# A change to a kernel

A Trainium2 kernel in raw Bass. Each change is traced through the code before it is run; then its result is given, and at the end why.

## The inputs

From the reference program:

~~~python
D_MODEL = 1024
BATCH = 1
SEQ = 256
DEPTH = 2
POOL_GROUPS = 4
POOL_GROUP_DIM = 64
POOL_WINDOWS = (2, 4, 8, 16)
D_POOL = POOL_GROUPS * POOL_GROUP_DIM
D_CONV = 256
CONV_WIDTH = 31
N_HEADS = 8
N_KV_HEADS = 2
HEAD_DIM = 64
D_ATTN = N_HEADS * HEAD_DIM
D_KV = N_KV_HEADS * HEAD_DIM
IDX_HEADS = 8
IDX_DIM = 64
TOPK_MAX = 256
Q_BLOCK = 128
ROPE_THETA = 10000.0
N_BRANCH = 3
IN_SIZES = (D_POOL, 2 * D_CONV, D_ATTN, D_KV, D_KV, IDX_HEADS * IDX_DIM, IDX_DIM, IDX_HEADS, N_BRANCH * D_MODEL)
D_IN = sum(IN_SIZES)
D_FF = 2816
FFN_CONV_WIDTH = 3
LN_EPS = 1e-5
DEEPNORM_ALPHA = (2 * DEPTH) ** 0.25
DEEPNORM_BETA = (8 * DEPTH) ** -0.25
DEPTH_2 = 4
GRID_W = 64
CTX_LEN = 256
N_MIXERS = 3
MIX_WIDTH = D_MODEL
A_HEADS = 16
A_KV_HEADS = 4
A_GROUP = A_HEADS // A_KV_HEADS
A_IN = A_HEADS * HEAD_DIM + 2 * A_KV_HEADS * HEAD_DIM + MIX_WIDTH
B_HEADS = MIX_WIDTH // HEAD_DIM
WIN_H = 8
WIN_W = 16
B_IN = 3 * B_HEADS * HEAD_DIM + MIX_WIDTH
C_V_DIM = 2 * HEAD_DIM
def setup_inputs(seed=0):
    out = dict(first_inputs(seed))
    for name, value in second_inputs(seed + 1).items():
        if name != "x":
            out[name + "_2"] = value
    return out
def setup_inputs(seed=0):
    import zlib
    import numpy as np
    out = dict(_drawn_inputs(seed))
    spreads = {}
    factors = {'b_in': 5.788,
     'conv_dw_b': 7.286,
     'conv_ln_g': 8.0,
     'conv_ln_b': 8.0,
     'ffn_dw_b': 6.487,
     'norm_g_2': 8.0,
     'ada_b_2': 7.906,
     'a_q_g_2': 8.0,
     'a_k_g_2': 8.0,
     'b_q_g_2': 8.0,
     'b_k_g_2': 8.0,
     'b_rpb_2': 8.0,
     'c_q_g_2': 8.0,
     'c_k_g_2': 8.0,
     'c_lam_q1_2': 64.0,
     'c_lam_k1_2': 64.0,
     'c_lam_q2_2': 7.067,
     'c_lam_k2_2': 8.0,
     'c_subln_g_2': 8.0}
    for name, (base, spread) in spreads.items():
        noise = np.random.default_rng([zlib.crc32(name.encode()), seed]).standard_normal(out[name].shape)
        drawn = base * np.exp(spread * noise) if base else spread * noise
        out[name] = __import__('jax').numpy.asarray(drawn.astype(out[name].dtype))
    for name, factor in factors.items():
        out[name] = (out[name] * factor).astype(out[name].dtype)
    return out
~~~

## The kernel

This version passes the check below. Parts that the changes do not touch are left out, as marked.

~~~python
from contextlib import ExitStack
import math
import concourse.bass as bass
import numpy as np
from concourse import mybir
P = 128
D = 1024
KC = D // P
T = 256
C = 256
N2 = T + C
DEPTH = 2
DEPTH2 = 4
HD = 64
D_IN = 5192
OFF_POOL, OFF_CONV, OFF_Q, OFF_K, OFF_V, OFF_QI, OFF_KI, OFF_WI, OFF_G = 0, 256, 768, 1280, 1408, 1536, 2048, 2112, 2120
TAPS = 31
D_FF = 2816
FC = D_FF // P
NG = 3 * KC
TOPK = 64
ALPHA = (2 * DEPTH) ** 0.25
LN_EPS = 1e-5
# ... lines 24 to 28 left out
RING = 4
SPLITS = 3
ATT_LAG = 15
AHEAD = 2
FILL = [2, 2, 2, 2, 2]
# ... lines 34 to 36 left out
ROPE_ORDER = np.array([s * 32 + b * 16 + f for b in range(2) for s in range(2) for f in range(16)])
# ... lines 38 to 50 left out
    def put(name, w):
        nonlocal at
        out[name] = (at, w)
        at += w
# ... lines 55 to 71 left out
CL, NC_COLS = const_layout()
N_TILES = DEPTH * (5 + 1 + 4 + 2 + 5 + NG + KC + KC + 2 * FC + FC) + DEPTH2 * 24 + sum(
    2 * n_kv_chunks(k) + 3 * KC for k in KINDS)
def tile_plan():
    plan, at = "", {}
    def put(name, l, kinds):
        nonlocal plan
        at[name, l] = len(plan)
        plan += kinds
    def after_norm(i, name, l, kinds):
        nonlocal plan
        plan += kinds[:2] + "RRRR" * FILL[i]
# ... lines 84 to 91 stand in the diff
        put("down", l, "D" * FC)
    put("ln", 2 * DEPTH, "RRRR" * FILL[2 * DEPTH])
    for L, kind in enumerate(KINDS):
# ... lines 95 to 103 left out
PLAN, AT = tile_plan()
SPLIT_NO = np.cumsum([k != "R" for k in PLAN]) - 1
def build_program(nc, wall, consts, pos, x_in, ctx_in, nbias, y_out):
# ... lines 107 to 112 left out
    with ExitStack() as stack:
# ... lines 114 to 136 left out
        gates = arena[:, 4096:10240].rearrange("p (m t) -> p m t", m=NG)
        q1 = arena[:, 10240:11264].rearrange("p (m t) -> p m t", m=4)
        qi1 = arena[:, 11264:12288].rearrange("p (m t) -> p m t", m=4)
        k1 = arena[:, 12288:12544]
        ki1 = arena[:, 12544:12800]
# ... lines 142 to 147 left out
        half = arena[:, 15360:15360 + DEPTH * (4 + NG + 2)].rearrange("p (l n) -> p l n", l=DEPTH)
        cos1 = arena[:, 15872:16128]; sin1 = arena[:, 16128:16384]
# ... lines 150 to 153 left out
        rstd = sb("rstd", [P, N2])
# ... lines 155 to 158 left out
        raw = sb("raw", [P, 2, N2])
# ... lines 160 to 162 left out
        pr = sb("pr", [P, 3, N2])
# ... lines 164 to 168 left out
        zt = sb("zt", [P, 2, N2]); zh = sb("zh", [P, 2, N2]); zs = sb("zs", [P, 2, N2])
# ... lines 170 to 173 left out
        W1 = TAPS - 1 + T
        cpad = r1f[:, 0:2 * W1].rearrange("p (j t) -> p j t", j=2)
        cacc = r1f[:, 576:576 + 2 * T].rearrange("p (j t) -> p j t", j=2)
        upool = r1f[:, 1100:1100 + 2 * (16 + T)].rearrange("p (j t) -> p j t", j=2)
        ypool, yconv, oT1 = d1[:, 0:2, :], d1[:, 2:4, :], d1[:, 4:8, :]
# ... lines 179 to 185 stand in the diff
        fst = d1[:, 0:6, :]
        posi, ki32 = d1[:, 5, :].bitcast(I32), d1[:, 6, :].bitcast(I32)
        NBm = small[:, 0:8]
# ... lines 189 to 202 left out
        sbk = [psum(f"score{i}") for i in range(2)]
        tb = psum("tbank")
        ob = psum("obank")
        st = psum("stat")
        def cc(name, i=0, n=1):
            o, _ = CL[name]
            return cst[:, o + i:o + i + n]
# ... lines 210 to 213 left out
        names = """ss_used pads consts_in pos_in x_in ctx_in bias_in0 bias_in1 bias_in2 bias_in3 out_done
# ... lines 215 to 219 left out
            s_ready s_relu relu_used score_ready s_max exp_done t_ready t_read o_ready o_read oT_ready
            y_evac y_gated merged_ready mix_evac mix_used ff_evac ff_conv ff_tanh ff_ready
            k_sq ss_ready rk_ready q_sq qss_ready qss_read rq_ready z_evac zs_ready gated_ready comb_ready
            oss_ready ors_ready osb_ready osb_full nb_used v_ready k_used lam_sum lam_exp gs_ready yo_evac yo_used st_read""".split()
        S = {n: sem(n) for n in names}
        wslot = [sem(f"wslot{i}") for i in range(RING)]
        slot_used = [sem(f"slot_used{i}") for i in range(RING)]
        def lo_parts(eng, who, last, state):
            while state["lo"] <= min(last, N_TILES - 1):
# ... lines 229 to 234 stand in the diff
                        .then_inc(slot_used[t % RING], 1)
        block = stack.enter_context(nc.Block())
        def units(kind, need_ctx):
            tiles = (0, 1, 2) if need_ctx else (0, 1)
            if kind == "C":
                return [(t, m) for t in tiles for m in range(2)]
            return [(t, hh) for hh in range(2) for t in tiles]
# ... lines 242 to 261 left out
        def up_bank(l, i):
            before = 2 * FILL[0] + l * (17 + NG + 2 * KC + KC + 2 * FILL[1] + 2 * FC + KC + 2 * FILL[2])
            rows = FILL[1 + 2 * l] * (1 if i < 3 else 2)
            return (before + 17 + NG + 2 * KC + KC + rows + i) % 3
        def ada_rows(r):
            return (pr[:, 1:3, :] if r < sum(FILL) else shf)[0:2, r % 2, :]
        def nrm(m):
            return (sbk[0], sbk[1], tb, st)[m % 4][:, (m // 4) * T:(m // 4) * T + T]
        def wait_scores_read(eng, s):
            if s < 0:
                return
# ... lines 273 to 279 stand in the diff
                eng.wait_ge(S["exp_done"], s - 16 * DEPTH + 8 * DEPTH + 1)
        @block.sync
        def _(sp):
# ... lines 283 to 285 left out
            for s in range(RING):
                sp.dma_start(ring[:, s, :, :], wall[s].rearrange("p (k n) -> p k n", k=KC)).then_inc(wslot[s], 16)
            sp.dma_start(x2[:, :, T:N2], ctx_in).then_inc(S["ctx_in"], 16)
            whole = N_TILES // RING
            with sp.Fori(1, whole) as g:
                for s in range(RING):
                    sp.wait_ge(slot_used[s], g)
                    sp.dma_start(ring[:, s, :, :], wall[g * RING + s].rearrange("p (k n) -> p k n", k=KC)).then_inc(wslot[s], 16)
            for t in range(whole * RING, N_TILES):
                sp.wait_ge(slot_used[t % RING], t // RING)
                sp.dma_start(ring[:, t % RING, :, :], wall[t].rearrange("p (k n) -> p k n", k=KC)).then_inc(wslot[t % RING], 16)
# ... lines 297 to 301 left out
        def _(pe):
            n = dict(tile=0, g=0, s=0, t=0, o=0, h=0, ada=0)
            c_vec = sc_c[:, :].rearrange("p (k v) -> p k v", v=2)
            def tile(after=0):
                t = n["tile"] + after
                if PLAN[t] == "R":
                    pe.wait_ge(wslot[t % RING], 16 * (t // RING + 1))
                    return ring[:, t % RING, :, :]
                return split_tile(t)
            def split_tile(t):
                pe.wait_ge(slot_used[t % RING], t // RING + 1)
                q = int(SPLIT_NO[t]) % SPLITS
                return w_hi[:, q, :, :], w_lo[:, q, :, :]
            def tile_done(ins):
                t = n["tile"]
                ins.then_inc(slot_used[t % RING] if PLAN[t] == "R" else S["split_done"], 1)
# ... lines 318 to 322 left out
            def bank():
                g = n["g"]
                if g >= 3:
                    pe.wait_ge(S["bank_read"], g - 2)
# ... lines 327 to 368 left out
            def layer_norm(i, first=None):
# ... lines 370 to 399 left out
                for k, _ in enumerate(chunk(h, T, h_wait, at)):
# ... lines 401 to 404 left out
                for _ in range(FILL[i]):
                    ada_columns()
# ... lines 407 to 413 stand in the diff
                for t in range(2):
                    for k in range(KC):
# ... lines 416 to 418 left out
                for t in range(2):
                    for k in range(KC):
# ... lines 421 to 427 stand in the diff
                    u = i - ATT_LAG
                    if i < 8:
                        if i == 0:
                            pe.wait_ge(S["roped"], l * 10 + 5)
# ... lines 432 to 435 left out
                        bk = sbk[s % 2]
                        pe.matmul(bk[:, 0:P], qi1[a:a + HD, i // 2, 0:P], ki1[a:a + HD, 0:P], start=True, stop=True)
# ... lines 438 to 440 left out
                    if 0 <= u < 8:
                        if u == 0:
                            pe.wait_ge(S["roped"], l * 10 + 10)
# ... lines 444 to 474 left out
                    if i == 8:
                        pe.wait_ge(S["pool_mixed"], l + 1)
                        bd = cw(f"pool_bd{l}").rearrange("p (j n) -> p j n", j=2)
# ... lines 478 to 489 stand in the diff
                        ins.then_inc(S["cvar"], 1)
                pe.wait_ge(S["o_read"], n["o"])
# ... lines 492 to 537 left out
            def block2(L):
# ... lines 539 to 549 left out
                def ones_head(j):
# ... lines 551 to 553 left out
                    pe.matmul(st[:, :], cw("ones_head"), sq[:, j % 2, :], start=True, stop=True).then_inc(S["ss_ready"], 1)
# ... lines 555 to 585 left out
                def scores(c, u):
# ... lines 587 to 590 left out
                    if u == 0:
                        pe.wait_ge(S["roped"], rbase(L) + nk + c + 1)
# ... lines 593 to 695 left out
        def _(act):
            n = dict(tile=0, g=0, step=0, ada=0, row=0, hi=0)
            def seq(ins):
                n["step"] += 1
                ins.then_inc(S["act_step"], 1)
                act.wait_ge(S["act_step"], n["step"])
            def op(tiles=1, at=None):
                n["tile"] += tiles
                if at is not None:
                    act.wait_ge(S["split_done"], int(SPLIT_NO[at]) + 1)
                elif tiles:
                    hi_parts(n["tile"] - 1 + AHEAD)
                    t = n["tile"] - 1
                    if PLAN[t] == "R":
                        act.wait_ge(slot_used[t % RING], t // RING + 1)
                    else:
                        act.wait_ge(S["split_done"], int(SPLIT_NO[t]) + 1)
                n["g"] += 1
                return gb[(n["g"] - 1) % 3]
            def hi_parts(last):
                while n["hi"] <= min(last, N_TILES - 1):
                    t = n["hi"]
                    n["hi"] += 1
                    if PLAN[t] != "R":
                        q = int(SPLIT_NO[t])
                        act.wait_ge(wslot[t % RING], 16 * (t // RING + 1))
                        if q >= SPLITS:
                            act.wait_ge(S["split_done"], q - SPLITS + 1)
                        act.activation(w_hi[:, q % SPLITS, :, :], ring[:, t % RING, :, :], ACT.Copy).then_inc(S["hi_ready"], 1)
            def ada_row_out():
# ... lines 726 to 732 left out
                act.sem_inc(S["bank_read"], 1)
                act.sem_inc(S["ada_row"], 1)
                n["row"] += 1
            def ada_columns_out():
# ... lines 737 to 741 left out
                act.sem_inc(S["bank_read"], 1)
                act.sem_inc(S["ada_evac"], 1)
            def ada_columns_all(rows):
                act.wait_ge(S["bank_read"], n["g"])
                for _ in range(rows):
                    ada_columns_out()
            def layer_norm(i, b_name, first=True):
# ... lines 749 to 752 left out
                for m in range(KC):
                    act.wait_ge(S["centred"], i * KC + m + 1)
                    act.activation(sq8[:, m, :], d1[:, m, :], ACT.Square).then_inc(S["squared"], 1)
                act.wait_ge(S["var_ready"], i + 1)
                seq(act.activation(lnv[:, 0:T], ob[:, 0:T], ACT.Ln, bias=EPC[:, 0:1]))
                act.sem_inc(S["var_read"], 1)
                seq(act.activation(rstd[:, 0:T], lnv[:, 0:T], ACT.Exp, scale=-0.5))
                act.activation(zh[:, 0, 0:T], rstd[:, 0:T], ACT.Square).then_inc(S["rstd_ready"], 1)
                for m in range(KC):
                    act.wait_ge(S["normed"], i * KC + m + 1)
                    if first:
                        act.activation(g_hi[:, m, :], nrm(m), ACT.Identity, bias=cc(b_name, m)).then_inc(S["h_hi_ready"], 1)
                    else:
                        act.activation(x2[:, m, 0:T], d1[:, m, :], ACT.Identity, bias=cc(b_name, m)).then_inc(S["h_full"], 1)
                for _ in range(FILL[i]):
                    ada_row_out()
                if first:
                    act.wait_ge(S["h_ready"], (i + 1) * KC)
                    for m in range(KC):
                        act.activation(x2[:, m, 0:T], nrm(m), ACT.Identity, bias=cc(b_name, m)).then_inc(S["h_full"], 1)
                else:
                    ada_columns_all(FILL[i])
            def block1(l):
# ... lines 776 to 805 stand in the diff
                    act.sem_inc(S["bank_read"], 1)
                act.sem_inc(S["pool_in"], 1)
                plain(f"b_k{l}", 0, 5)
                for j in range(4):
                    plain(f"b_q{l}", j, 6 + j)
# ... lines 811 to 821 stand in the diff
                        act.wait_ge(S["s_max"], U + 1)
                        for t, (a, z) in enumerate(((0, P), (P, 3 * P))):
                            ins = act.activation(pr[:, u % 3, a:z], e1[:, u % 2, a:z], ACT.Exp, bias=NBm[:, 2 * (u % 4) + t:2 * (u % 4) + t + 1],
# ... lines 825 to 827 left out
                    act.activation(gates[:, i, :], b[:, 0:T], ACT.Tanh, bias=half[:, l, 4 + i:5 + i], scale=0.5)\
                        .then_inc(S["bank_read"], 1)
                    if i == 8:
                        act.wait_ge(S["pool_mm"], l + 1)
# ... lines 832 to 848 stand in the diff
                            ins = act.activation(zt[:, j, T:2 * T], cacc[:, j, :], ACT.Identity, bias=half[:, l, 4 + NG + j:5 + NG + j], scale=0.5)
                        ins.then_inc(S["conv_t"], 1)
                for m in range(KC):
# ... lines 852 to 855 left out
                    act.activation(yev[:, m % 2, :], b[:, :], ACT.Copy, scale=0.5).then_inc(S["bank_read"], 1)
# ... lines 857 to 859 left out
                    act.sem_inc(S["bank_read"], 1)
                    act.sem_inc(S["y_evac"], 1)
# ... lines 862 to 865 left out
                early = n["tile"] - 2 - 4 * FILL[1 + 2 * l]
                for j in range(FC):
                    J = l * FC + j
                    for v in range(2):
# ... lines 870 to 873 left out
                        act.activation(fst[:, e, :], b[:, 0:T], ACT.Identity, bias=cc(f"ffn_b{l}", v * FC + j),
                                       scale=cc(f"ffn_w{l}", 3 * (v * FC + j) + 2)).then_inc(S["ff_evac"], 1)
# ... lines 876 to 883 left out
            def ff_tanh(J):
# ... lines 885 to 887 left out
                act.activation(sbk[J % 2][:, 0:T], fst[:, 2 * (J % 3), :], ACT.Tanh, scale=0.5).then_inc(S["ff_tanh"], 1)
            def residual_chunk(l, which, m, tiles):
# ... lines 890 to 894 left out
                act.sem_inc(S["bank_read"], 1)
                act.sem_inc(S["mix_evac"], 1)
            def block2(L):
# ... lines 898 to 903 left out
                for m in range(KC):
# ... lines 905 to 911 left out
                    act.activation(sq[:, m % 4, :], x2[:, m, :], ACT.Square).then_inc(S["x2_sq"], 1)
# ... lines 913 to 915 left out
                act.activation(zh[:, 0, :], rstd[:, :], ACT.Square).then_inc(S["rstd_ready"], 1)
# ... lines 917 to 926 left out
                def evac_qk(R, dst_sq, gain, signal, N):
# ... lines 928 to 931 left out
                    act.activation(raw[:, R % 2, 0:N], b[:, 0:N], ACT.Identity, scale=gain).then_inc(S["raw_ready"], 1)
                    act.wait_ge(S["raw_ready"], R + 1)
                    act.sem_inc(S["bank_read"], 1)
                    act.sem_inc(signal, 1)
                def rk(j):
# ... lines 937 to 939 left out
                    if J >= 2:
                        act.wait_ge(S["roped"], rbase(L) + j - 1 if j >= 2 else rbase(L))
                    seq(act.activation(zt[:, j % 2, :], lnv, ACT.Exp, scale=-0.5))
                    act.activation(zh[:, j % 2, :], zt[:, j % 2, :], ACT.Square).then_inc(S["rk_ready"], 1)
                for j in range(nk):
                    b = op()
                    seq(act.activation(vv[:, :, j * P:(j + 1) * P], b[:, :].rearrange("p (t n) -> p t n", t=4), ACT.Copy))
                    act.sem_inc(S["bank_read"], 1)
                    act.sem_inc(S["v_ready"], 1)
# ... lines 949 to 957 left out
                def evac_z(c):
# ... lines 959 to 964 left out
                    act.sem_inc(S["bank_read"], 1)
                    act.sem_inc(S["z_evac"], 1)
                turned_n = tbase(L)
                def keys(c, u):
# ... lines 969 to 971 left out
                    act.activation(pt[:, (c * NU + u) // 2 % 2, :], tb[:, :], ACT.Copy).then_inc(S["t_read"], 1)
# ... lines 973 to 988 left out
                act.wait_ge(S["roped"], rbase(L) + nk)
# ... lines 990 to 1031 left out
                for m in range(KC):
# ... lines 1033 to 1039 left out
                    act.sem_inc(S["bank_read"], 1)
                    act.sem_inc(S["yo_evac"], 1)
# ... lines 1042 to 1046 left out
            act.activation(th_c[:, :], cw("c"), ACT.Tanh, scale=0.5).then_inc(S["c_tanh"], 1)
# ... lines 1048 to 1053 left out
        def _(dve):
            n = dict(step=0, t=0, o=0, h=0, lo=0)
            def split_to(last):
                lo_parts(dve, "D", last, n)
            def seq(ins):
                n["step"] += 1
                ins.then_inc(S["dve_step"], 1)
                dve.wait_ge(S["dve_step"], n["step"])
            def refine(y, y2, mean_sq, scale, eps, read=None):
                x = zs[:, 0, 0:y.shape[1]]
                ins = dve.tensor_scalar(x, mean_sq, scale, eps, ALU.mult, ALU.add)
                seq(ins)
                if read:
                    dve.sem_inc(S[read], 1)
                seq(dve.scalar_tensor_tensor(y2, y2, -0.5, x, ALU.mult, ALU.mult))
                seq(dve.scalar_tensor_tensor(y, y2, 1.5, y, ALU.add, ALU.mult))
            def layer_norm(i, g_name, b_name=None):
                dve.wait_ge(S["mean_ready"], i + 1)
                for m in range(KC):
                    dve.tensor_tensor(d1[:, m, :], r1[:, m, :], st[:, 0:T], ALU.subtract).then_inc(S["centred"], 1)
# ... lines 1074 to 1084 left out
                for m in range(KC):
                    dve.scalar_tensor_tensor(nrm(m) if b_name else d1[:, m, :], d1[:, m, :], cc(g_name, m), rs, ALU.mult, ALU.mult).then_inc(S["normed"], 1)
# ... lines 1087 to 1091 left out
            def rope_start(R, N, cos, dst):
# ... lines 1093 to 1095 left out
                dve.stream_shuffle(shf[:, R % 2, 0:N], raw[:, R % 2, 0:N], [(i + 16) % 32 for i in range(32)]).then_inc(S["shuffled"], 1)
                seq(dve.tensor_tensor(dst, raw[:, R % 2, 0:N], cos, ALU.mult))
                dve.sem_inc(S["raw_used"], 1)
            def rope_end(R, N, dst, scale=None):
                dve.wait_ge(S["sin_mul"], turned(R) + 1)
                ins = dve.tensor_tensor(dst, dst, rot[:, R % 2, 0:N], ALU.add)
                if scale is not None:
                    seq(ins)
                    ins = dve.tensor_tensor(dst, dst, scale, ALU.mult)
                ins.then_inc(S["roped"], 1)
            def rope(R, N, cos, dst):
                rope_start(R, N, cos, dst)
                rope_end(R, N, dst)
            def block1(l):
# ... lines 1110 to 1131 stand in the diff
                        if i == 0:
                            dve.wait_ge(S["v1_ready"], l + 1)
# ... lines 1134 to 1165 stand in the diff
                                seq(dve.max(M8, score[:, a:z]))
                                seq(dve.match_replace(score[:, a:z], M8, score[:, a:z], TAKEN))
                        seq(dve.tensor_scalar(amask, score, TAKEN / 10, NEG, ALU.is_gt, ALU.mult))
# ... lines 1169 to 1181 left out
                    if 0 <= u - 1 < 8:
# ... lines 1183 to 1187 left out
                        dve.tensor_copy(pt[:, v % 2, 0:384], tb[:, 0:384]).then_inc(S["t_read"], 1)
                        n["t"] += 1
                        dve.wait_ge(S["o_ready"], n["o"] + 1)
                        h = (v // 2) * P + HD * (v % 2)
                        for t in range(2):
# ... lines 1193 to 1207 stand in the diff
                ins.then_inc(S["yconv_ready"], 1)
                for half_ in range(2):
                    dve.wait_ge(S["t_ready"], n["t"] + 1)
                    seq(dve.tensor_copy(oT1[:, 2 * half_:2 * half_ + 2, :], tb[:, :].rearrange("p (c t) -> p c t", c=2)))
                    dve.sem_inc(S["t_read"], 1)
                    n["t"] += 1
                dve.sem_inc(S["oT_ready"], 1)
                for m in range(KC):
                    M = l * KC + m
                    split_to(AT["out", l] + m + AHEAD)
# ... lines 1218 to 1228 left out
                for j in range(FC):
                    J = l * FC + j
                    for v in range(2):
# ... lines 1232 to 1238 left out
                        dve.sem_inc(S["bank_read"], 1)
                        if v == 0:
                            dve.sem_inc(S["ff_conv"], 1)
# ... lines 1242 to 1262 left out
            def block2(L):
# ... lines 1264 to 1268 left out
                bias = cst[:, CL["ada_b"][0] + 24 * L:CL["ada_b"][0] + 24 * L + 24]
# ... lines 1270 to 1277 left out
                for m in range(KC):
                    dve.tensor_tensor(h2[:, m, :], x2[:, m, :], rstd[:, :], ALU.mult).then_inc(S["normed"], 1)
# ... lines 1280 to 1287 left out
                def plain_qk(R, N, dst, scale=None):
# ... lines 1289 to 1294 left out
                    dve.sem_inc(S["roped"], 1)
                    dve.sem_inc(S["raw_used"], 1)
                for j in range(nk):
                    R = rbase(L) + j
# ... lines 1299 to 1315 left out
                def q_rms(c):
                    a = 8 * (c % 2)
                    dve.wait_ge(S["qss_ready"], L * KC + c + 1)
                    dve.tensor_scalar(RQP[:, a:a + NQ // HD], st[:, 0:NQ // HD], HD * EPS, None, ALU.add).then_inc(S["qss_read"], 1)
                def biggest(c, u):
# ... lines 1321 to 1329 left out
                    if kind == "B" and t < 2:
# ... lines 1331 to 1336 left out
                        if t == 1:
                            dve.sem_inc(S["nb_used"], 1)
# ... lines 1339 to 1365 left out
                def group(c, u):
# ... lines 1367 to 1376 left out
                    dve.tensor_copy(pt[:, g % 2, :], tb[:, :]).then_inc(S["t_read"], 1)
                    n["t"] += 1
                def output(c, u):
# ... lines 1380 to 1398 left out
                    if u == NU - 1:
                        dve.sem_inc(S["osb_full" if kind == "C" else "osb_ready"], 1)
                def gate_out(c):
# ... lines 1402 to 1405 left out
                    dve.sem_inc(S["t_read"], 1)
                    dve.sem_inc(S["gated_ready"], 1)
# ... lines 1408 to 1476 left out
            dve.sem_inc(S["rope_args"], 1)
# ... lines 1478 to 1483 left out
            dve.sem_inc(S["lam_sum"], 1)
# ... lines 1485 to 1494 left out
            dve.sem_inc(S["dve_setup"], 1)
# ... lines 1496 to 1502 left out
        def _(pool):
            n = dict(step=0, lo=0)
            def seq(ins):
                n["step"] += 1
                ins.then_inc(S["pool_step"], 1)
                pool.wait_ge(S["pool_step"], n["step"])
            def sin_mul(R, N, sin):
                pool.wait_ge(S["shuffled"], turned(R) + 1)
                if R >= 2:
                    pool.wait_ge(S["roped"], R - 1)
                pool.tensor_tensor(rot[:, R % 2, 0:N], shf[:, R % 2, 0:N], sin, ALU.mult).then_inc(S["sin_mul"], 1)
            def split_to(last):
                lo_parts(pool, "P", last, n)
            def window_sums(l):
# ... lines 1517 to 1522 left out
                for j in range(2):
# ... lines 1524 to 1532 left out
                    else:
                        seq(pool.tensor_tensor(b[:, 3:E], a[:, 3:E], a[:, 1:E - 2], ALU.add))
                        yield
                        seq(pool.tensor_tensor(a[:, 7:E], b[:, 7:E], b[:, 3:E - 4], ALU.add))
                        yield
                        seq(pool.tensor_tensor(pmix[0:HD, 1, :], a[0:HD, 16:E], rc[0:HD, 1, :], ALU.mult))
                        yield
                        seq(pool.tensor_tensor(b[HD:P, 16:E], a[HD:P, 16:E], a[HD:P, 8:E - 8], ALU.add))
                        yield
                        seq(pool.tensor_tensor(pmix[HD:P, 1, :], b[HD:P, 16:E], rc[HD:P, 1, :], ALU.mult))
                        yield
                seq(pool.tensor_tensor(pmix[:, 0, :], pmix[:, 0, :], u[:, 0, 16:E], ALU.subtract))
# ... lines 1545 to 1551 stand in the diff
                pool.tensor_scalar(wi, v1[:, 2 * P:2 * P + 16], (HD * 8) ** -0.5, None, ALU.mult).then_inc(S["v1_ready"], 1)
                sums = window_sums(l)
                for j in range(5, 10):
                    split_to(AT["heads", l] + 12 + j - 5 + AHEAD)
                    sin_mul(10 * l + j, T, sin1)
                    pool.wait_ge(S["sin_mul"], turned(10 * l + j) + 1)
                    next(sums)
                for i in range(NG):
# ... lines 1560 to 1566 stand in the diff
                    pool.wait_ge(S["y_gated"], M + 1)
                    x = zs[:, m % 2, 0:T]
                    seq(pool.tensor_tensor(x, x, zh[:, m % 2, 0:T], ALU.add))
                    seq(pool.tensor_tensor(x, x, zh[:, m % 2, T:2 * T], ALU.add))
                    seq(pool.tensor_copy(m_hi[:, m, :], x))
                    pool.tensor_tensor(m_lo[:, m, :], x, m_hi[:, m, :].bitcast(F), ALU.subtract).then_inc(S["merged_ready"], 1)
                split_to(AT["down", l])
            def block2(L):
# ... lines 1575 to 1604 left out
                def z_side(c):
# ... lines 1606 to 1610 left out
                    pool.tensor_tensor(zs[:, c % 2, 0:NQ], zs[:, c % 2, 0:NQ], zh[:, c % 2, 0:NQ], ALU.add).then_inc(S["zs_ready"], 1)
# ... lines 1612 to 1643 left out
def w_tile(w):
    out = np.zeros((P, KC, P), w.dtype)
    k = w.shape[0] // P
    out[:, :k, :w.shape[1]] = w.reshape(k, P, -1).transpose(1, 0, 2)
    return out.reshape(P, KC * P)
def chunks(v):
    return v.reshape(-1, P).T
def pack_weights(a):
    tiles = []
    ada = [a["ada_w_2"][L][2 * i * P:2 * (i + 1) * P, r * 4 * P:(r + 1) * 4 * P] for L in range(DEPTH2) for r in range(6) for i in range(4)]
    def fill(n):
        for _ in range(n):
            tiles.append(ada.pop(0).reshape(2, P, 4 * P).transpose(1, 0, 2).reshape(P, KC * P))
    q1 = head_cols(PAIRS1, ROPE_ORDER)
# ... lines 1658 to 1672 stand in the diff
        for c in range(4):
            tiles.append(w_tile(w[:, OFF_Q + q1[c]]))
        for i in range(NG):
            tiles.append(w_tile(w[:, OFF_G + i * P:OFF_G + (i + 1) * P]))
        rows = np.concatenate(head_cols(PAIRS1))
        for m in range(KC):
            s = slice(m * P, (m + 1) * P)
            tiles.append(w_tile(np.concatenate([a["w_pool_out"][l][:, s], a["w_conv_out"][l][:, s], a["w_attn_out"][l][rows][:, s]])))
        for m in range(KC):
            tiles.append(w_tile(a["w_o"][l][:, m * P:(m + 1) * P]))
# ... lines 1683 to 1724 left out
def pack_consts(a):
    out = np.zeros((P, NC_COLS), np.float32)
    def put(name, v):
        o, w = CL[name]
        v = np.asarray(v)
        out[:, o:o + w] = v.reshape(v.shape[0], -1) if v.ndim > 1 else np.broadcast_to(v.reshape(P, 1) if v.size == P and w == 1 else v, (P, w))
    put("ident", np.eye(P)); put("ones_d", np.full((P, P), 1 / D)); put("ones_c", np.full((P, P), 1 / 256))
    heads = np.kron(np.eye(2), np.ones((HD, HD)))
# ... lines 1733 to 1738 left out
    for g, win in enumerate((2, 4, 8, 16)):
# ... lines 1740 to 1752 left out
    q1 = head_cols(PAIRS1, ROPE_ORDER)
# ... lines 1754 to 1814 left out
~~~

## The check

Each version is built for the chip and then run in the instruction-level simulator with its race detector on. The run must end, and the outputs must be finite and agree with the reference within bounds. A version can fail by a data race, a semaphore race, a deadlock, NaN or inf, wrong values, a read of memory that it has not written, or a refusal by the build. The simulator fills memory that was never written with NaN and refuses most reads of bytes that still belong to an earlier tile.

## Change 1, to the kernel above

~~~diff
--- before.py
+++ after.py
@@ -84,8 +84,8 @@
         at[name, l] = len(plan) - 2
         plan += kinds[2:]
     for l in range(DEPTH):
-        after_norm(2 * l, "heads", l, "DDDDD" + "R" + "D" * 11)
-        put("gates", l, "P" * NG)
+        after_norm(2 * l, "heads", l, "DD" + "DPDPDPD" + "R" + "PDPDPDP")
+        put("gates", l, "PPDPPDPP" + "P" * (NG - 8))
         put("out", l, "R" * KC)
         put("w_o", l, "D" * KC)
         after_norm(1 + 2 * l, "up", l, "PP" * FC)
@@ -179,7 +179,6 @@
         pmix = zs[:, :, 0:T]
         ptmp = zh[:, :, 0:272]
         score = eb[:, 0, 0:384]; amask = eb[:, 1, 0:384]
-        relu = raw[:, :, 0:384]
         e1 = shf[:, :, 0:384]
         yev = pt
         mev = rot
@@ -229,6 +228,7 @@
                 t = state["lo"]
                 state["lo"] += 1
                 if PLAN[t] == who:
+                    state["split"] = t
                     q = int(SPLIT_NO[t])
                     eng.wait_ge(S["hi_ready"], q + 1)
                     eng.tensor_tensor(w_lo[:, q % SPLITS, :, :], ring[:, t % RING, :, :], w_hi[:, q % SPLITS, :, :].bitcast(F), ALU.subtract)\
@@ -273,7 +273,7 @@
             if s < 16 * DEPTH:
                 l, i = s // 16, s % 16
                 if i < 8:
-                    eng.wait_ge(S["s_relu"], 8 * l + i + 1)
+                    eng.wait_ge(S["relu_used"], 8 * l + i + 1)
                 else:
                     eng.wait_ge(S["exp_done"], 8 * l + i - 8 + 1)
             else:
@@ -407,7 +407,7 @@
             def block1(l):
                 h = lambda k: (g_hi[:, k, :], g_lo[:, k, :])
                 layer_norm(2 * l, True)
-                for _ in range(2):
+                for _ in range(1 + 5):
                     run(chunk(h, T))
                 w, out = tile(), bank()
                 pe.wait_ge(S["h_full"], (2 * l + 1) * KC)
@@ -421,7 +421,7 @@
                         ins = pe.matmul(out[:, 2 * P + 8 * t:2 * P + 8 * t + 8], x2[:, k, t * P:(t + 1) * P], wiw[:, k, :],
                                         start=(k == 0), stop=(k == KC - 1))
                 tile_done(ins)
-                for _ in range(4 + 2 + 5):
+                for _ in range(2 + 5):
                     run(chunk(h, T))
                 for i in range(NG):
                     gate = chunk(h, T)
@@ -478,12 +478,12 @@
                         for j in range(2):
                             ins = pe.matmul(ob[:, j * T:(j + 1) * T], bd[:, j, :], pmix[:, j, :], start=True, stop=True)
                         ins.then_inc(S["pool_mm"], 1)
-                    if i == 9:
+                    if i == 1:
                         pe.wait_ge(S["conv_done"], l + 1)
                         for j in range(2):
                             ins = pe.matmul(st[:, 0:T], cw("ones_c"), cacc[:, j, :], start=(j == 0), stop=(j == 1))
                         ins.then_inc(S["cmean"], 1)
-                    if i == 10:
+                    if i == 3:
                         pe.wait_ge(S["csq"], l + 1)
                         for j in range(2):
                             ins = pe.matmul(st[:, T:2 * T], cw("ones_c"), sq8[:, j, :], start=(j == 0), stop=(j == 1))
@@ -776,30 +776,30 @@
                 layer_norm(2 * l, f"ln2_b{l - 1}" if l else "ln_in_b")
                 early = n["tile"] - 2 - 4 * FILL[2 * l]
                 def plain(name, j, k):
-                    b = op(0, early + k) if k < 2 else op()
+                    b = op()
                     R = 10 * l + k
                     if R >= 2:
                         act.wait_ge(S["raw_used"], R - 1)
                     act.activation(raw[:, R % 2, 0:T], b[:, 0:T], ACT.Identity, bias=cc(name, j)).then_inc(S["raw_ready"], 1)
                     act.wait_ge(S["raw_ready"], R + 1)
                     act.sem_inc(S["bank_read"], 1)
+                for j in range(2):
+                    b = op(0, early) if j == 0 else op()
+                    seq(act.activation(zt[:, j, 0:T], b[:, 0:T], ACT.Identity, bias=half[:, l, 2 * j:2 * j + 1], scale=0.5))
+                    act.sem_inc(S["bank_read"], 1)
+                    if j == 1:
+                        ada_columns_all(FILL[2 * l])
+                    b = op(0, early + 1) if j == 0 else op()
+                    seq(act.activation(zt[:, j, T:2 * T], b[:, 0:T], ACT.Tanh, bias=half[:, l, 2 * j + 1:2 * j + 2], scale=0.5))
+                    act.sem_inc(S["bank_read"], 1)
+                    act.sem_inc(S["conv_ab"], 1)
                 plain(f"b_ki{l}", 0, 0)
                 for j in range(4):
                     plain(f"b_qi{l}", j, 1 + j)
-                    if j == 1:
-                        ada_columns_all(FILL[2 * l])
                 b = op()
                 seq(act.activation(pt[:, 0, 0:272], b[:, 0:272], ACT.Copy))
                 act.sem_inc(S["bank_read"], 1)
                 act.sem_inc(S["vw_evac"], 1)
-                for j in range(2):
-                    b = op()
-                    seq(act.activation(zt[:, j, 0:T], b[:, 0:T], ACT.Identity, bias=half[:, l, 2 * j:2 * j + 1], scale=0.5))
-                    act.sem_inc(S["bank_read"], 1)
-                    b = op()
-                    seq(act.activation(zt[:, j, T:2 * T], b[:, 0:T], ACT.Tanh, bias=half[:, l, 2 * j + 1:2 * j + 2], scale=0.5))
-                    act.sem_inc(S["bank_read"], 1)
-                    act.sem_inc(S["conv_ab"], 1)
                 for j in range(2):
                     b = op()
                     seq(act.activation(upool[:, j, 16:16 + T], b[:, 0:T], ACT.Identity, bias=cc(f"b_pool{l}", j)))
@@ -811,11 +811,7 @@
                 for i in range(NG):
                     if i < 8:
                         act.wait_ge(S["s_ready"], 16 * l + i + 1)
-                        if 8 * l + i >= 2:
-                            act.wait_ge(S["relu_used"], 8 * l + i - 1)
-                        if i == 0:
-                            act.wait_ge(S["roped"], 10 * l + 10)
-                        act.activation(relu[:, i % 2, :], sbk[i % 2][:, 0:384], ACT.Relu).then_inc(S["s_relu"], 1)
+                        act.activation(sbk[i % 2][:, 0:384], sbk[i % 2][:, 0:384], ACT.Relu).then_inc(S["s_relu"], 1)
                     u = i - ATT_LAG
                     if 0 <= u < 8:
                         U = 8 * l + u
@@ -832,17 +828,17 @@
                         for j in range(2):
                             ins = act.activation(ypool[:, j, :], ob[:, j * T:(j + 1) * T], ACT.Copy, scale=cc(f"pool_s{l}", j))
                         ins.then_inc(S["ypool_ready"], 1)
-                    if i == 9:
+                    if i == 1:
                         act.wait_ge(S["conv_centred"], l + 1)
                         for j in range(2):
                             ins = act.activation(sq8[:, j, :], cacc[:, j, :], ACT.Square)
                         ins.then_inc(S["csq"], 1)
-                    if i == 10:
+                    if i == 3:
                         act.wait_ge(S["cvar"], l + 1)
                         seq(act.activation(lnv[:, 0:T], st[:, T:2 * T], ACT.Ln, bias=EPC[:, 0:1]))
                         seq(act.activation(rstd[:, 0:T], lnv[:, 0:T], ACT.Exp, scale=-0.5))
-                        act.activation(zh[:, 0, 0:T], rstd[:, 0:T], ACT.Square).then_inc(S["crstd"], 1)
-                    if i == 21:
+                        act.activation(pr[:, 1, 0:T], rstd[:, 0:T], ACT.Square).then_inc(S["crstd"], 1)
+                    if i == 12:
                         act.wait_ge(S["conv_n"], l + 1)
                         for j in range(2):
                             act.activation(zt[:, j, 0:T], cacc[:, j, :], ACT.Tanh, bias=half[:, l, 4 + NG + j:5 + NG + j], scale=0.5)
@@ -1110,22 +1106,47 @@
                 seq(dve.memset(cpad[:, :, 0:TAPS - 1], 0.0))
                 dve.memset(upool[:, :, 0:16], 0.0).then_inc(S["pads"], 1)
                 first = AT["heads", l]
-                split_to(first + 2)
-                rope(10 * l, T, cos1, ki1)
-                for j in range(4):
-                    split_to(first + 1 + j + AHEAD)
-                    rope(10 * l + 1 + j, T, cos1, qi1[:, j, :])
-                for j in range(2):
-                    split_to(first + 7 + 2 * j + AHEAD)
+                def conv_input(j):
                     dve.wait_ge(S["conv_ab"], 2 * l + j + 1)
                     dve.scalar_tensor_tensor(cpad[:, j, TAPS - 1:TAPS - 1 + T], zt[:, j, T:2 * T], 1.0, zt[:, j, 0:T], ALU.add, ALU.mult)\
                         .then_inc(S["conv_in"], 1)
-                split_to(first + 12 + AHEAD)
-                rope(10 * l + 5, T, cos1, k1)
-                for j in range(4):
-                    split_to(first + 13 + j + AHEAD)
-                    rope(10 * l + 6 + j, T, cos1, q1[:, j, :])
-                dve.wait_ge(S["conv_in"], 2 * l + 2)
+                def conv_taps():
+                    for j in range(2):
+                        acc = tb[:, j * T:(j + 1) * T]
+                        dve.wait_ge(S["conv_in"], 2 * l + j + 1)
+                        for k in range(TAPS):
+                            w = cc(f"taps{l}", j * TAPS + k)
+                            win = cpad[:, j, k:k + T]
+                            if k == 0:
+                                seq(dve.tensor_scalar(acc, win, w, cc(f"dw_b{l}", j), ALU.mult, ALU.add))
+                            elif k < TAPS - 1:
+                                seq(dve.scalar_tensor_tensor(acc, win, w, acc, ALU.mult, ALU.add))
+                            else:
+                                ins = dve.scalar_tensor_tensor(cacc[:, j, :], win, w, acc, ALU.mult, ALU.add)
+                                if j == 0:
+                                    seq(ins)
+                                else:
+                                    ins.then_inc(S["conv_done"], 1)
+                            yield
+                conv = conv_taps()
+                def taps(k):
+                    for _ in range(k):
+                        next(conv, None)
+                split_to(first + 2)
+                conv_input(0)
+                for t in range(2, 17):
+                    split_to(first + t + AHEAD)
+                    taps(4 if 4 <= t < 9 or t > 11 else 5)
+                    if t == 3:
+                        conv_input(1)
+                    elif t == 4:
+                        rope(10 * l, T, cos1, ki1)
+                    elif t < 9 and t > 4:
+                        rope(10 * l + t - 4, T, cos1, qi1[:, t - 5, :])
+                    elif t == 12:
+                        rope(10 * l + 5, T, cos1, k1)
+                    elif t > 12:
+                        rope(10 * l + t - 7, T, cos1, q1[:, t - 13, :])
                 for i in range(NG):
                     if i < 8:
                         dve.wait_ge(S["s_relu"], 8 * l + i + 1)
@@ -1134,32 +1155,31 @@
                         for t, (a, z) in enumerate(((0, P), (P, 3 * P))):
                             w = wi[:, 8 * t + i:8 * t + i + 1]
                             if i == 0:
-                                ins = dve.tensor_scalar(score[:, a:z], relu[:, i % 2, a:z], w, None, ALU.mult)
+                                ins = dve.tensor_scalar(score[:, a:z], sbk[i % 2][:, a:z], w, None, ALU.mult)
                             else:
-                                ins = dve.scalar_tensor_tensor(score[:, a:z], relu[:, i % 2, a:z], w, score[:, a:z], ALU.mult, ALU.add)
+                                ins = dve.scalar_tensor_tensor(score[:, a:z], sbk[i % 2][:, a:z], w, score[:, a:z], ALU.mult, ALU.add)
                             if t == 0:
                                 seq(ins)
                         ins.then_inc(S["relu_used"], 1)
                         dve.wait_ge(S["relu_used"], 8 * l + i + 1)
-                        for k in range(4 * i, min(4 * i + 4, TAPS)):
-                            for j in range(2):
-                                w = cc(f"taps{l}", j * TAPS + k)
-                                win = cpad[:, j, k:k + T]
-                                if k == 0:
-                                    ins = dve.tensor_scalar(cacc[:, j, :], win, w, cc(f"dw_b{l}", j), ALU.mult, ALU.add)
-                                else:
-                                    ins = dve.scalar_tensor_tensor(cacc[:, j, :], win, w, cacc[:, j, :], ALU.mult, ALU.add)
-                                if not (k == TAPS - 1 and j == 1):
-                                    n["step"] += 1
-                                    ins.then_inc(S["dve_step"], 1)
-                                    dve.wait_ge(S["dve_step"], n["step"] - (1 if not (j == 1) else 0))
-                        if i == 7:
-                            ins.then_inc(S["conv_done"], 1)
-                    if i == 9:
+                    if i == 1:
                         dve.wait_ge(S["conv_done"], l + 1)
                         dve.wait_ge(S["cmean"], l + 1)
                         seq(dve.tensor_tensor(cacc[:, 0, :], cacc[:, 0, :], st[:, 0:T], ALU.subtract))
                         dve.tensor_tensor(cacc[:, 1, :], cacc[:, 1, :], st[:, 0:T], ALU.subtract).then_inc(S["conv_centred"], 1)
+                    if i == 4:
+                        x = st[:, T:2 * T]
+                        dve.wait_ge(S["crstd"], l + 1)
+                        dve.wait_ge(S["conv_centred"], l + 1)
+                        seq(dve.tensor_scalar(x, x, LN_EPS, None, ALU.add))
+                        seq(dve.scalar_tensor_tensor(x, pr[:, 1, 0:T], -0.5, x, ALU.mult, ALU.mult))
+                        seq(dve.scalar_tensor_tensor(x, x, 1.5, rstd[:, 0:T], ALU.add, ALU.mult))
+                        for j in range(2):
+                            ins = dve.scalar_tensor_tensor(cacc[:, j, :], cacc[:, j, :], cc(f"cln_g{l}", j), x, ALU.mult, ALU.mult)
+                            if j == 0:
+                                seq(ins)
+                        ins.then_inc(S["conv_n"], 1)
+                    if i == 8:
                         seq(dve.tensor_tensor(score, score, cw("cmask"), ALU.add))
                         for a, z in ((0, P), (P, 3 * P)):
                             for _ in range(TOPK // 8):
@@ -1193,15 +1213,8 @@
                             ins = dve.tensor_scalar(o1[:, t, h:h + HD], ob[:, t * HD:(t + 1) * HD], RC[:, j2 + t:j2 + t + 1], None, ALU.mult)
                         ins.then_inc(S["o_read"], 1)
                         n["o"] += 1
-                    if i == 12:
-                        dve.wait_ge(S["crstd"], l + 1)
-                        refine(rstd[:, 0:T], zh[:, 0, 0:T], st[:, T:2 * T], 1.0, LN_EPS)
-                        dve.wait_ge(S["conv_centred"], l + 1)
-                        for j in range(2):
-                            ins = dve.scalar_tensor_tensor(cacc[:, j, :], cacc[:, j, :], cc(f"cln_g{l}", j), rstd[:, 0:T], ALU.mult, ALU.mult)
-                            if j == 0:
-                                seq(ins)
-                        ins.then_inc(S["conv_n"], 1)
+                    if i < 8:
+                        split_to(AT["gates", l] + i + AHEAD)
                 dve.wait_ge(S["conv_t"], l + 1)
                 for j in range(2):
                     ins = dve.scalar_tensor_tensor(yconv[:, j, :], zt[:, j, 0:T], 1.0, zt[:, j, T:2 * T], ALU.add, ALU.mult)
@@ -1545,7 +1558,9 @@
                 yield
                 pool.tensor_tensor(pmix[:, 1, :], pmix[:, 1, :], u[:, 1, 16:E], ALU.subtract).then_inc(S["pool_mixed"], 1)
             def block1(l):
+                split_to(AT["heads", l] + 3 + AHEAD)
                 for j in range(5):
+                    split_to(AT["heads", l] + 4 + j + AHEAD)
                     sin_mul(10 * l + j, T, sin1)
                 pool.wait_ge(S["vw_evac"], l + 1)
                 seq(pool.tensor_tensor(v1, pt[:, 0, 0:272], cw(f"vwi_b{l}"), ALU.add))
@@ -1560,7 +1575,7 @@
                     t = AT["gates", l] + i + AHEAD
                     split_to(t)
                     if i <= KC:
-                        pool.wait_ge(slot_used[t % RING], t // RING + 1)
+                        pool.wait_ge(slot_used[n["split"] % RING], n["split"] // RING + 1)
                         next(sums, None)
                 for m in range(KC):
                     M = l * KC + m
@@ -1658,15 +1673,15 @@
     two = np.concatenate([ROPE_ORDER, HD + ROPE_ORDER])
     for l in range(DEPTH):
         w = a["w_in"][l]
+        for j in range(2):
+            for o in (0, 256):
+                tiles.append(w_tile(w[:, OFF_CONV + o + j * P:OFF_CONV + o + (j + 1) * P]))
+            if j == 0:
+                fill(4 * FILL[2 * l])
         tiles.append(w_tile(w[:, OFF_KI + np.concatenate([ROPE_ORDER, ROPE_ORDER])]))
         for c in range(4):
             tiles.append(w_tile(w[:, OFF_QI + c * P + two]))
-            if c == 0:
-                fill(4 * FILL[2 * l])
         tiles.append(w_tile(w[:, OFF_V:OFF_V + P]))
-        for j in range(2):
-            for o in (0, 256):
-                tiles.append(w_tile(w[:, OFF_CONV + o + j * P:OFF_CONV + o + (j + 1) * P]))
         for j in range(2):
             tiles.append(w_tile(w[:, OFF_POOL + j * P:OFF_POOL + (j + 1) * P]))
         tiles.append(w_tile(w[:, OFF_K + two]))
~~~

### Trace

1. The diff, hunk by hunk.
- tile_plan: heads kinds become D D | D P D P D P D R P D P D P D P. Gates begin PPDPPDPP.
- `relu` alias on `raw` goes. `lo_parts` records `state["split"]`. `wait_scores_read` uses `relu_used`.
- PE: 6 chunks before the R tile and 7 after. cmean moves to i=1, cvar to i=3.
- ACT: conv input chunks first; relu in place in `sbk`; csq at i=1; crstd at i=3 into `pr[:,1]`; conv_t at i=12.
- DVE: taps spread over the heads, accumulated in `tb`; centring at i=1, refinement in `st` at i=4, top-k at i=8; splits at the end of i<8.
- Pool: splits among the first five ropes; waits on `n["split"]`. pack_weights: conv tiles first.

2. Do plan, packing and consumers agree? The plan has 2+7+1+7 = 17 tiles, as before. Relative indices: 0-3 conv, 4 ki, 5-8 qi, 9 R (vw), 10-11 pool, 12 k, 13-16 q. Packing emits two conv tiles, then `fill`, then the other two, matching `kinds[:2]` plus the R run. PE formerly had 5 chunks before R with `range(2)` visible, so `layer_norm` takes 3; now 3+6 = 9, then 7 after. ACT takes indices 0 and 1 with `op(0, early)` and `op(0, early + 1)`, and index 2 with `op()`, and `ada_columns_all` follows that third evacuation as before. All agree.

3. Can the mixed splits deadlock? ACT's `op()` for index k makes the hi parts up to k+2 before waiting for k.
- DVE t=2 needs hi 4: made at op 2, after split_done of index 1; before it ACT only evacuates 0 and 1. Good.
- DVE t=3 `conv_input(1)` needs index 3, whose lo part is Pool's from `split_to(... + 3 + AHEAD)`. Hi 3 comes at op 2 at the latest, hi 5 at op 3 once index 2 is done. Good.
- Middle: Pool j=1 splits 7 before sin_mul(1). Hi 7 comes at op 5, which needs index 4 done. Index 7 runs afterwards. Pool j=4 splits 10: hi at op 8, needing index 6 done (9 is R).
- Pool j=5 wants 12 and 14: hi 12 at op 10, hi 14 at op 12 before the `raw_used` wait, needing index 11, whose lo is DVE's at t=9. Pool j=7 wants 16: hi at op 14, reached once raw_used is 5, then 6, meaning ropes 0 to 5, whose sin_mul came at Pool j=5. Good.
- Last: DVE t=13 splits 15 (hi at op 13). Pool j=8 and 9 split gates 0 and 1. No cycle found.

4. Do `slot_used` increments from three engines race? Tile t+4 in a slot is loaded only after SP's wait for t's increment, and its lo part waits for `hi_ready`, itself behind `wslot`. So increments on a slot are chained. Pool's `n["split"]` exists from index 3 onward and names its own last split; later increments only raise the value. `w_lo` slot q%3 is guarded by ACT's split_done wait before hi q. This closes.

5. Gates loop. g2 and g5 are D. DVE splits g2 at the end of i=0: hi g2 comes at ACT's gate 0, needing head 16 done. It splits g5 at the end of i=3: hi g5 at ACT's gate 3, needing g2. PE i=1 waits for conv_done, which DVE raises before its gate loop, whose last head trips t=15 and t=16 have only P tiles to split. DVE i=1 waits cmean, ACT i=1 waits conv_centred, PE i=3 waits csq, ACT i=3 waits cvar, DVE i=4 waits crstd. ACT's relu 4 follows crstd in its program and DVE waits for both. Scores s=4 need relu_used 3, from DVE i=2. No backward wait appears.

6. How many taps run? t=2,3: 10; t=4..8: 20, total 30; t=9,10,11: 15, total 45; t=12..16: 20, total 65, against 62 yields. Channel half 1 begins at t=9, after `conv_input(1)` at t=3. Step 62 falls at t=16 and increments conv_done. Every earlier step goes through `seq`, so the accumulator read-after-write is held. `next(conv, None)` absorbs the surplus.

7. Is `tb` free at t=2? `nrm(2)` and `nrm(6)` live there, and ACT reads them for x2. DVE waited for conv_ab, raised after a `seq` ACT instruction that stands behind those reads in ACT's queue. The Trainium skill (PSUM page) states that ScalarE's queue is strict FIFO; the x2 reads therefore precede the zt evacuation whose completion is awaited. DVE's own reads of nrm are covered by ACT's wait for `h_ready`, `(i + 1) * KC`, which stands before its x2 reads and so before the `conv_ab` that DVE awaits. Later PE transposes into tb come after PE's i=1 wait on conv_done. No two engines meet in the bank.

8. Are the PSUM operands legal? The Trainium skill's PSUM page allows VectorE one tensor input from PSUM and 4-byte writes. Taps read `win` (SBUF) and `acc` (PSUM). Scores read `sbk` and `score` (eb). Refinement reads `pr` with x, x with `rstd`, `cacc` with x. Each has one. ACT reads and writes `sbk` as fp32 with equal patterns.

9. `sbk` order: PE rewrites after relu_used of s-2, raised on the second, final read. The first reader of each pair is `seq`ed. The nrm data in sbk precedes PE's h_full wait of (2l+1)*KC. The dropped roped and relu_used waits guarded `raw`, no longer touched by relu.

10. `st`: cmean in columns 0:T is read by DVE before conv_centred; cvar is written after csq, which follows. ACT's Ln is sequenced before crstd. DVE then has st alone until the next norm.

11. `pr[:,1,0:T]`: ada rows sit in `pr[0:2, 1:3]`, but their columns are evacuated in `ada_columns_all` before this write. DVE reads it at i=4 through `seq`; ACT overwrites it with exp at u=1 (i=16), behind an s_max that DVE raises later. Moving away from zh and zs also keeps it clear of Pool's `ptmp`, and of `pmix`, which is live until i=8.

12. `zt` at i=12 waits conv_n (DVE i=4), and the conv inputs were read earlier. `cacc` (r1f 576:1088) does not overlap cpad (0:572) or upool (1100 up). In-place scaling at i=4 comes after crstd, hence after the squares and the mean matmul.

13. Values: the refinement has the same formula as `refine`: eps added, -0.5·y²·x, +1.5, times y. Top-k at i=8 follows all eight heads. `half` is now used sooner by ACT, right after norm 0; its writer is left out, as are the aliases of `sq8` and `lnv`, so these stay unclosed.

14. Weighing. No certain fault was found. The riskiest new access is the tap accumulation in `tb` against ACT's reads of nrm, closed by `dve.wait_ge(S["conv_ab"], 2 * l + j + 1)` and ACT's FIFO queue. The residue is hidden lines: a race over `half`, `sq8` or `lnv`. The forecast is a pass.

Verdict before the run: it passes the check (chance of passing: 80 in 100).

### Result

The version passed the check. It also gave the right result on a Trainium2 chip.

## Why change 1 passed

A near version deadlocked:

~~~text
DeadlockException: Deadlock detected!
simulate(): machine quiescent with 11 timeline(s) still parked — deadlock:
  Core 0: PL waits for ACT, ACT waits for PE, PE waits for PL.
  The program has branches, so an instruction said to be still to come may never run.
  Core 0: PL is stuck at I-24972 (TensorTensor, kernel.py:234): hi_ready (Sem111) is 21 and must be >= 23. ACT I-14594 (Activation, kernel.py:724) would add 1, but comes 3 instructions after I-14589, where ACT is stuck; 322 more instructions would add to it.
[cut]
~~~

From that version to this one:

~~~diff
--- before.py
+++ after.py
@@ -1214,4 +1214,6 @@
                         ins.then_inc(S["o_read"], 1)
                         n["o"] += 1
+                    if i < 8:
+                        split_to(AT["gates", l] + i + AHEAD)
                 dve.wait_ge(S["conv_t"], l + 1)
                 for j in range(2):
~~~

The easiest place to break was the new gate plan `"PPDPPDPP"`, which gives DVE two gate tiles, g2 and g5. What keeps it right is `if i < 8: split_to(AT["gates", l] + i + AHEAD)` inside DVE's gate loop. DVE makes g2's low part at i=0 and g5's at i=3.

The near version lacks those lines. Its next DVE split is `split_to(AT["out", l] + m + AHEAD)`, after the loop. In layer 0 the heads hold 16 split tiles, so g2 is split number 18, g4 is 20 and g6 is 22.

The message has `hi_ready` at 21, with high parts 0 to 20 made, and Pool needing 23 at the low-part subtraction. That fits Pool at g6. At gate 2, ACT's `hi_parts` has reached g4, and ACT likely then waits for `split_done` 19. PE likely waits for g2's `slot_used` in `split_tile`. The message names Pool as PE's partner, not DVE. By the code g2's missing low part is DVE's, and DVE likely waits in its loop for a later `s_relu`.

The rule comes from the code: an engine that owns a tile must split it before it waits on work behind that tile's matmul. The message confirms the stall.

The trace in hindsight. Step 5 decided it: DVE splits g2 at i=0 and g5 at i=3, and g5's high part needs g2 done, exactly what the near run lacks.

Step 3 is false in "reached once raw_used is 5, then 6, meaning ropes 0 to 5". In layer 0 the wait is `R - 1`, so k=5 needs 4 and k=6 needs 5. Op 14's high part follows those, so ropes 0 to 4 suffice. The conclusion holds.

Step 13 left `half`, `sq8` and `lnv` open because their lines are left out. The pass settles them for the simulator's checks, and the chip run gave the right result. Step 10's claim that DVE has `st` alone also rested partly on left-out lines.

To carry over. When a plan string hands some tiles of a stretch to another engine, check that this engine's loop calls its split for each such tile before it waits on anything behind that tile's matmul.
